# A change to a kernel

A Trainium2 kernel in raw Bass. Each change is traced through the code before it is run; then its result is given, and at the end why.

## The inputs

From the reference program:

~~~python
D_MODEL = 1024
BATCH = 1
SEQ = 256
DEPTH = 1
HG_HEADS = 8
HG_KEY_DIM = 128
HG_VAL_DIM = D_MODEL // HG_HEADS
HG_KEY = HG_HEADS * HG_KEY_DIM
HG_VAL = HG_HEADS * HG_VAL_DIM
HG_CHUNK = 64
SG_GROUPS = 8
SG_GROUP_DIM = 64
SG_WIDTH = SG_GROUPS * SG_GROUP_DIM
SG_CHUNK = 128
FFN_HIDDEN = ((8 * D_MODEL // 3 + 255) // 256) * 256
PLE_DIM = 256
EPS = 1e-6
IN_SPLITS = (HG_KEY, HG_KEY, HG_KEY, HG_VAL, HG_VAL, SG_WIDTH, SG_WIDTH, D_MODEL, D_MODEL)
N_IN = HG_KEY * 3 + HG_VAL * 2 + SG_WIDTH * 2 + D_MODEL * 2
DEPTH_2 = 2
N_MIXERS = 2
FOURIER_GROUPS = 4
FOURIER_GROUP_DIM = D_MODEL // FOURIER_GROUPS
RET_HEADS = 4
RET_QK_DIM = D_MODEL // RET_HEADS
RET_V_DIM = 2 * RET_QK_DIM
RET_CHUNK = 128
ROPE_BASE = 10000.0
D_FF = -(-8 * D_MODEL // (3 * 256)) * 256
_drawn_inputs = setup_inputs
def setup_inputs(seed=0):
    out = dict(first_inputs(seed))
    for name, value in second_inputs(seed + 1).items():
        if name != "x":
            out[name + "_2"] = value
    return out
def setup_inputs(seed=0):
    import zlib
    import numpy as np
    out = dict(_drawn_inputs(seed))
    spreads = {}
    factors = {'sg_b': 2.684,
     'sg_ln_b': 5.742,
     'b_ada_2': 6.359,
     'norm_mix_g_2': 8.0,
     'norm_ffn_g_2': 8.0,
     'final_norm_g_2': 2.824,
     'b_ada_final_2': 4.281}
    for name, (base, spread) in spreads.items():
        noise = np.random.default_rng([zlib.crc32(name.encode()), seed]).standard_normal(out[name].shape)
        drawn = base * np.exp(spread * noise) if base else spread * noise
        out[name] = __import__('jax').numpy.asarray(drawn.astype(out[name].dtype))
    for name, factor in factors.items():
        out[name] = (out[name] * factor).astype(out[name].dtype)
    return out
~~~

## The kernel

This version passes the check below. Parts that the changes do not touch are left out, as marked.

~~~python
from contextlib import ExitStack
import concourse.bass as bass
from concourse import mybir
F32 = mybir.dt.float32
F32R = mybir.dt.float32r
U8 = mybir.dt.uint8
ALU = mybir.AluOpType
ACT = mybir.ActivationFunctionType
AX = mybir.AxisListType
P = 128
S = 256
TT = S // P
# ... lines 13 to 17 left out
HEADS = 8
HH = HEADS // 2
# ... lines 20 to 28 left out
STAGES = [("zu", 2), ("zv", 2), ("qa", 2), ("fa", 2), ("ba", 2), ("zi", 4), ("zg", 4),
          ("qb", 2), ("fb", 2), ("bb", 2), ("ga", 4), ("gb", 4), ("wb", 2), ("wa", 4),
# ... lines 31 to 40 left out
BANKS = 4
# ... lines 42 to 72 left out
def plan_psum():
    use, u = {}, 0
    for name, n in [("zu", 1), ("zv", 1), ("qa", 1), ("fa", 1), ("ba", 1), ("zi", 2), ("zg", 2),
                    ("qb", 1), ("fb", 1), ("bb", 1), ("ga", 2), ("gb", 2), ("wb", 2), ("wa", 2),
# ... lines 77 to 82 left out
    table = [("norm0", 4, "split"), ("rstd", 1, "rows_read"), ("sgu", 2, "sgu_read"), ("pa", 16, "p_copied"),
             ("offa", 2, "off_copied"), ("pva", 2, "pv_read"), ("tb", 2, "split"), ("pb", 16, "p_copied"),
# ... lines 85 to 90 left out
             ("norm4", 4, "norm"), ("sc", 4, "sc_read"), ("rows2", 2, "row_copied"),
# ... lines 92 to 108 left out
USE, JOB, RELEASE, SPLIT = plan_psum()
def tile_job(name, t, half=0):
# ... lines 111 to 126 left out
def program(nc, stream, x, pT, cols, rows, sg_wT, masks, ident, dft, rot, decay, out):
    with ExitStack() as ctx:
        base = (nc.sbuf_base + 255) // 256 * 256
        def sb(name, kb, shape, dt=F32):
            return nc.alloc_sbuf_tensor_at(name, shape, dt, offset=int(base + kb * 1024))
# ... lines 132 to 139 left out
        ones_r = sb("ones", 172.53125, [P, P], F32R)
        ones = ones_r[:].bitcast(F32)
# ... lines 142 to 154 left out
        ga = sb("ga", 156, [P, TT, D])
        gb = sb("gb", 193.25, [P, TT, D])
        vv = sb("vv", 164, [P, TT, D])
        zg = sb("zg", 185.25, [P, TT, D])
        hgrow = sb("hgrow", 201.25, [P, 2, 512])
        msk = sb("msk", 205.25, [P, 8, P], U8)
        sgw = sb("sgw", 185.25, [P, HEADS, P])
        vg = sb("vg", 189.25, [P, TT, 512])
        lnrow = sb("lnrow", 193.25, [P, 2, 512])
        qf = sb("qf", 112, [P, HH, S])
        qb = sb("qb", 116, [P, HH, S])
        kf = sb("kf", 120, [P, HH, S])
        kb = sb("kb", 124, [P, HH, S])
        tf = sb("tf", 128, [P, HH, S])
# ... lines 169 to 174 stand in the diff
        mskf = sb("mskf", 88, [P, 8, P])
        osq = sb("osq", 88, [P, TT, 512])
        on = sb("on", 92, [P, TT, 512])
        prow = sb("prow", 185.25, [P, 2, D])
        praw = sb("praw", 193.25, [P, 2, S])
        pt = [sb("pt_hi", 195.25, [P, 2, S], F32R), sb("pt_lo", 197.25, [P, 2, S], F32R)]
        dg = [sb("dg_hi", 88, [P, KT, P], F32R), sb("dg_lo", 92, [P, KT, P], F32R)]
        dgb = [sb("dgb_hi", 185.25, [P, KT, P], F32R), sb("dgb_lo", 189.25, [P, KT, P], F32R)]
        modr = sb("modr", 174.3125, [P, 2, KT], F32R)
        prod = sb("prod", 92, [P, 2, TT, 256])
        csr = sb("csr", 112, [P, 2, 768])
        cs = [sb("cs_hi", 185.25, [P, 2, 768], F32R), sb("cs_lo", 191.25, [P, 2, 768], F32R)]
        grow = [sb("grow0", 201.25, [P, D]), sb("grow1", 197.25, [P, D])]
        tt = [sb("tt_hi", 112, [P, TT, 4, 2 * HALF], F32R), sb("tt_lo", 134, [P, TT, 4, 2 * HALF], F32R)]
# ... lines 189 to 204 left out
        tp = [ctx.enter_context(nc.psum_tensor(f"tp{i}", [P, 512], F32)) for i in range(BANKS)]
        warm = tp[BANKS - 1]
        sems = {}
        def sem(name):
            if name not in sems:
                sems[name] = ctx.enter_context(nc.semaphore(name))
            return sems[name]
# ... lines 212 to 223 left out
        evac = [sem("evac0"), sem("evac1")]
        tp_done = sem("tp_done")
# ... lines 226 to 241 left out
        x_again = [sem("x_again0"), sem("x_again1")]
        prow_in = sem("prow_in")
        p_in = sem("p_in")
        dft_in = sem("dft_in")
        rot_in = sem("rot_in")
        decay_in = sem("decay_in")
        out_done = sem("out_done")
        out_ready = sem("out_ready")
        fin_done = sem("fin_done")
        last_half = sem("last_half")
        consts = sem("consts")
        zg_done = sem("zg_done")
        step = sem("step")
        a_step = sem("a_step")
        lb_e = sem("lb_e")
# ... lines 257 to 262 stand in the diff
        hg_tot = sem("hg_tot")
        pv_sq = sem("pv_sq")
        a_out = sem("a_out")
        b_out = sem("b_out")
        merged = sem("merged")
        silu_done = sem("silu_done")
        pt_hi = sem("pt_hi")
        pt_done = sem("pt_done")
        sig_done = sem("sig_done")
        cs_hi = sem("cs_hi")
        cs_done = sem("cs_done")
        dg_done = sem("dg_done")
        rot_done = sem("rot_done")
        mix_done = sem("mix_done")
        mix_hi = sem("mix_hi")
# ... lines 278 to 291 left out
        def wait_evac(eng, use):
            eng.wait_ge(evac[use % 2], use // 2 + 1)
# ... lines 294 to 316 left out
        def _(pool):
# ... lines 318 to 337 left out
            pool.wait_ge(tp_done, JOB["ta"] + 4)
            pool.dma_start(prow[:].rearrange("p a b -> p (a b)"),
                           rows[2:4, :].rearrange("(o a) b -> o (a b)", o=1).to_broadcast([P, 2 * D])).then_inc(prow_in, 16)
            for t in range(TT):
                pool.wait_ge(tp_done, JOB["tm"] + 2 * t + 2)
# ... lines 343 to 351 left out
            pool.wait_ge(tp_done, JOB["rows1"] + 2)
# ... lines 353 to 359 left out
        def _(pe):
# ... lines 361 to 368 left out
            def claim(k):
                if k >= BANKS:
                    name, value = RELEASE[k - BANKS]
                    pe.wait_ge(sem(name), value)
# ... lines 373 to 467 left out
            def outer_by_pieces(w, n, use, src, before, after):
# ... lines 469 to 507 left out
                for c in range(n - 4, n):
                    part(c, 1, 768, D, tp[BANKS - 1][:, 0:256], n - 4).then_inc(w_used, 1)
            def tiles(a):
                return lambda part, k, t: a[part][:, k, t * P:(t + 1) * P]
            def turn(k, srcs):
                claim(k)
                for n, a in enumerate(srcs):
                    mm = pe.transpose(tp[k % BANKS][:, n * P:(n + 1) * P], a, idn[:, 0:P])
                mm.then_inc(tp_done, 1)
# ... lines 517 to 532 left out
            def gate_rows(name, n_done, dg=dg):
                pe.wait_ge(dg_done, n_done)
                for half in range(2):
                    k = JOB[name] + half
                    claim(k)
                    for part in range(2):
                        mm = pe.matmul(tp[k % BANKS][:], ones_r[:],
                                       dg[part][:, 4 * half:4 * half + 4, :].rearrange("p a b -> p (a b)"),
                                       start=(part == 0), stop=(part == 1))
                    mm.then_inc(tp_done, 1)
# ... lines 543 to 559 left out
                    outer_by_pieces(W0[name], GROUPS, USE[name], tiles(gt), before, after)
            def embed():
                pe.wait_ge(pt_done, 1)
                w = W0["ple"]
                wait_chunk(w)
                for n in range(4):
                    t, half = n // 2, n % 2
                    claim(JOB["ple"] + n)
                    for k in range(2):
                        for m, (a, b) in enumerate([(1, 0), (0, 0), (0, 1)]):
                            mm = pe.matmul(tp[(JOB["ple"] + n) % BANKS][:], pt[a][:, k, t * P:(t + 1) * P],
                                           wsp[b][:, w % WS, k * D + half * 512:k * D + half * 512 + 512],
                                           start=(k == 0 and m == 0), stop=(k == 1 and m == 2))
                    mm.then_inc(tp_done, 1)
                claim_pair(USE["ffn0"])
# ... lines 575 to 585 stand in the diff
                        for hd in range(HH):
                            mm = pe.matmul(tp[k % BANKS][:, hd * P:(hd + 1) * P], sk[:, hd, s * P:(s + 1) * P],
                                           sq[:, hd, s * P:(s + 1) * P], start=True, stop=True)
                        mm.then_inc(tp_done, 1)
            def across(half):
                pe.wait_ge(hg_qupd, 8 * half + 8)
                pe.wait_ge(hg_kupd, 7 * half + 7)
                job = JOB["offa" if half == 0 else "offb"]
                for s in range(2):
                    k = job + s
                    claim(k)
                    ks, qs = (kf, qf) if s == 0 else (kb, qb)
                    for hd in range(HH):
                        mm = pe.matmul(tp[k % BANKS][:, hd * P:(hd + 1) * P], ks[:, hd, s * P:(s + 1) * P],
                                       qs[:, hd, (1 - s) * P:(2 - s) * P], start=True, stop=True)
                    mm.then_inc(tp_done, 1)
            def values(half):
                pe.wait_ge(sem("p_copied"), 16 * half + 16)
                pe.wait_ge(sem("off_copied"), 2 * half + 2)
                for t in range(TT):
                    k = JOB["pva" if half == 0 else "pvb"] + t
                    claim(k)
                    for hd in range(HH):
                        for s in range(2):
                            mm = pe.matmul(tp[k % BANKS][:, hd * P:(hd + 1) * P], at[:, s, hd, t * P:(t + 1) * P],
                                           vv[:, s, (HH * half + hd) * P:(HH * half + hd + 1) * P],
                                           start=(s == 0), stop=(s == 1))
                    mm.then_inc(tp_done, 1)
# ... lines 614 to 707 left out
            for name in ("qa", "fa", "ba"):
                for c in range(2):
                    if name == "qa" and c == 0:
                        claim_pair(USE["qa"])
                        first_feat(W0["qa"], USE["qa"])
                    else:
                        feat(W0[name] + c, USE[name], c)
                    if name == "ba" and c == 0:
                        pe.wait_ge(ln_done, 2)
                        pe.wait_ge(sgu_in, 48)
                        for t in range(TT):
                            k = JOB["sgu"] + t
                            claim(k)
                            for gr in range(8):
                                mm = pe.matmul(tp[k % BANKS][:, gr * 64:(gr + 1) * 64], sgw[:, gr, :],
                                               vg[:, t, gr * 64:(gr + 1) * 64], start=True, stop=True)
                            mm.then_inc(tp_done, 1)
            levels(0, "zi")
            for n, name in enumerate(("qb", "fb", "bb")):
                for c in range(2):
# ... lines 728 to 730 left out
                    if n == 1 and c == 1:
                        pe.wait_ge(b_out, 2)
# ... lines 733 to 759 left out
            def features(name, t, normed):
                for gr in range(4):
# ... lines 762 to 764 left out
                    claim(k)
                    for d in range(2):
                        for n, (a, b) in enumerate(passes(ht, cs)):
                            mm = pe.matmul(tp[k % BANKS][:, 0:2 * HALF].rearrange("p (a b) -> p a b", a=2),
# ... lines 769 to 771 left out
                    mm.then_inc(tp_done, 1)
# ... lines 773 to 804 left out
            for c in range(4):
# ... lines 806 to 808 left out
                if c:
                    for hd in ((), (0,), (1, 2), (3,))[c]:
                        k = JOB["sc"] + hd
                        claim(k)
                        for s in range(2):
                            for d in range(2):
                                mm = pe.matmul(tp[k % BANKS][:, s * S:(s + 1) * S], kr[:, hd, d, s * P:(s + 1) * P],
                                               qr[:, hd, d, :], start=(d == 0), stop=(d == 1))
                        mm.then_inc(tp_done, 1)
# ... lines 818 to 822 left out
            for c in range(8):
# ... lines 824 to 828 left out
                if c < RH:
                    for t in range(TT):
                        k = JOB["av"] + 2 * c + t
                        claim(k)
                        for s in range(2):
                            for n, (a, b) in enumerate([(ar_lo, vr_hi[:, s, c * RV:(c + 1) * RV]),
                                                        (ar_hi, vr_hi[:, s, c * RV:(c + 1) * RV]), (ar_hi, vr_lo[c][:, s, :])]):
                                mm = pe.matmul(tp[k % BANKS][:], a[:, c, s, t * P:(t + 1) * P], b,
                                               start=(s == 0 and n == 0), stop=(s == 1 and n == 2))
                        mm.then_inc(tp_done, 1)
# ... lines 839 to 848 left out
        def _(act):
            sc = nc.scalar
            act.dma_start(idn[:], ident).then_inc(idn_in, 16)
            act.dma_start(col[:], cols).then_inc(col_in, 16)
            def split_hi(w):
# ... lines 854 to 859 left out
                sc.activation(w_hi[:, w % WS, :], raw[:, n % RAW, :], ACT.Copy).then_inc(hi_done, 1)
# ... lines 861 to 864 left out
            def evacuate(dst, use, func, scale=1.0, last=True):
                ins = sc.activation(dst, pair[use % 2][:], func, scale=scale)
                if last:
                    ins.then_inc(evac[use % 2], 1)
            def hi(k, dst, src=None):
                if src is None:
                    at_least(act, tp_done, k + 1)
                    src = tp[k % BANKS][:]
                sc.activation(dst, src, ACT.Copy).then_inc(t_hi, 1)
            def norm_squares(q, t, n_x):
                act.wait_ge(x_ready, n_x) if n_x else act.wait_ge(x_in[t], 16)
                sc.activation(xn[:, t, :], xres[:, t, :], ACT.Square, accum_out=st[:, q, 0, 0:1]).then_inc(ss_done, 1)
            def norm_scaled(name, t, scale, shift, dst, half=1):
                k = tile_job(name, t, half)
                act.wait_ge(tp_done, k + 1)
                if k in SPLIT:
                    at_least(act, lo_done, SPLIT[k] - 1)
                for m in range(4):
                    f = 4 * half + m
                    ins = sc.activation(dst[:, m * P:(m + 1) * P], tp[k % BANKS][:, m * P:(m + 1) * P], ACT.Identity,
# ... lines 885 to 897 left out
                norm_hi(name, t, 1)
            def post_squares(q, t, w, use, halves):
                if t == 0:
                    act.wait_ge(half_ready, halves)
                else:
                    pair_ready(w)
                sc.activation(xn[:, t, :].rearrange("p (a b) -> p a b", a=2), pair[(use + t) % 2][:], ACT.Square,
                              accum_out=st[:, q, 0, 0:1]).then_inc(ss_done, 1)
            def turned(k, dst, q, t):
                hi(k, dst[0][:, 4 * q:4 * q + 4, t * P:(t + 1) * P], _four(tp[k % BANKS][:], k))
            def turned_tile(name, dst, t):
                for q in range(2):
                    turned(JOB[name] + 2 * t + q, dst, q, t)
            def _four(a, k):
                act.wait_ge(tp_done, k + 1)
# ... lines 913 to 928 stand in the diff
                sc.activation(v[5][:, :, 1, :], v[3][:, :, 1, :], ACT.Copy).then_inc(hg_staged, 1)
            def across(half):
                for s in range(2):
                    k = JOB["offa" if half == 0 else "offb"] + s
                    act.wait_ge(tp_done, k + 1)
                    if half:
                        act.wait_ge(tp_done, JOB["pva"] + 2)
                    sc.activation(at[:, s, :, (1 - s) * P:(2 - s) * P], tp[k % BANKS][:].rearrange("p (a b) -> p a b", a=HH),
                                  ACT.Copy).then_inc(sem("off_copied"), 1)
            def value_squares(half):
                for t in range(TT):
                    k = JOB["pva" if half == 0 else "pvb"] + t
                    act.wait_ge(tp_done, k + 1)
                    if half:
                        act.wait_ge(a_out, 2)
                    sc.activation(osq[:, t, :], tp[k % BANKS][:], ACT.Square).then_inc(pv_sq, 1)
            def hidden_his(jobs, j):
                k = JOB[jobs] + j
                hi(k, gt[0][:, 2 * j:2 * j + 2, :], _two(tp[k % BANKS][:], k))
            def ffn(name, jobs):
                w, use = W0[name], USE[name]
                for j in range(GROUPS):
                    pair_ready(w + 2 * j + 1)
                    if j >= 2:
                        act.wait_ge(tp_done, JOB[jobs] + j - 1)
                    sc.activation(prod[:, j % 2, :, :], pair[(use + j) % 2][:, :, 0:256], ACT.Silu).then_inc(silu_done, 1)
# ... lines 955 to 958 left out
            def _two(a, k):
                act.wait_ge(tp_done, k + 1)
                return a.rearrange("p (a b) -> p a b", a=2)
            def gate_rows(name, row):
                for half in range(2):
                    k = JOB[name] + half
                    act.wait_ge(tp_done, k + 1)
                    sc.activation(row[:, half * 512:(half + 1) * 512], tp[k % BANKS][:], ACT.Copy).then_inc(sem("row_copied"), 1)
            def hi_piece(w, q):
                act.wait_ge((first_in, next_in)[w][q], 16)
                sc.activation(w_hi[:, w, q * 512:(q + 1) * 512], raw[:, w, q * 512:(q + 1) * 512],
                              ACT.Copy).then_inc(hi_done, 1)
            def scaled_hi(t, half):
                k = tile_job("norm0", t, half)
                act.wait_ge(tp_done, k + 1)
                for m in range(4):
                    f = 4 * half + m
                    ins = sc.activation(hx[0][:, f, t * P:(t + 1) * P], tp[k % BANKS][:, m * P:(m + 1) * P], ACT.Identity,
# ... lines 977 to 980 left out
            def scaled_gelu(dst, use):
                act.wait_ge(rstd_done, RQ["norm0"] + 2)
                for t in range(TT):
                    ins = sc.activation(dst[:, t, :], pair[use % 2][:, t, :], ACT.Gelu, scale=st[:, RQ["norm0"] + t, 2, 0:1])
                ins.then_inc(evac[use % 2], 1)
# ... lines 986 to 1002 left out
            sc.activation(lbt[:, 1, :], lbt[:, 0, :], ACT.Exp).then_inc(lb_e, 1)
            act.wait_ge(sem("rows_read"), 1)
            sc.activation(ht[0][:], xg[:], ACT.Copy).then_inc(hn_hi, 1)
# ... lines 1006 to 1009 left out
            pair_ready(3)
            scaled_gelu(vg, USE["zv"])
            tick(3)
            def head_gates(half):
                q, f, b = ("qa", "fa", "ba") if half == 0 else ("qb", "fb", "bb")
                tick(W0[q])
                if half:
                    act.wait_ge(tp_done, JOB["offa"] + 2)
                    across(0)
                pair_ready(W0[q] + 1)
                as4 = "p a (b s) -> p (a b) s"
                sc.activation(qf[:], pair[USE[q] % 2][:].rearrange(as4, b=2), ACT.Silu).then_inc(evac[USE[q] % 2], 1)
                if half == 0:
                    act.wait_ge(crow_in, 16)
                    sc.activation(crow[:], crow[:], ACT.Silu).then_inc(ca_done, 1)
# ... lines 1025 to 1031 stand in the diff
                sc.activation(kf[:], pair[USE[f] % 2][:].rearrange(as4, b=2), ACT.Sigmoid, scale=-1.0).then_inc(evac[USE[f] % 2], 1)
                tick(W0[f] + 1)
                tick(W0[b])
                if half:
                    for t in range(TT):
                        hi(JOB["tb"] + t, bt[0][:, t, :])
# ... lines 1038 to 1043 stand in the diff
                tick(w - 3)
                tick(w - 2)
                for half in range(2):
                    norm_scaled(name, 0, scale, shift, hb[:, tile_job(name, 0, half) % 2, :], half)
                    norm_hi(name, 0, half)
                tick(w - 1)
                norm_squares(q + 1, 1, n_x + 1)
                tick(w)
                norm_his(name, 1, scale, shift)
            def gated_chunks(half, name0, plan):
                for lv in range(8):
                    w = W0[name0] + lv
                    if lv % 2 == 1:
                        pair_ready(w)
                        dst, func = plan[lv // 2]
                        use = USE[name0] + lv // 2
                        evacuate(dst, use, func)
                    tick(w)
                    if lv < 7:
                        stage_level(half, lv + 1)
            head_gates(0)
            gated_chunks(0, "zi", [(vv[:, :, 0:512], ACT.Copy), (vv[:, :, 512:1024], ACT.Copy),
                                   (zg[:, :, 0:512], ACT.Silu), (zg[:, :, 512:1024], ACT.Silu)])
            head_gates(1)
            gated_chunks(1, "ga", [(ga[:, :, 0:512], ACT.Sigmoid), (ga[:, :, 512:1024], ACT.Sigmoid),
                                   (gb[:, :, 0:512], ACT.Sigmoid), (gb[:, :, 512:1024], ACT.Sigmoid)])
            across(1)
            value_squares(1)
            tick(W0["wb"])
            turned_tile("ta", gt, 0)
            tick(W0["wb"] + 1)
            turned_tile("ta", gt, 1)
            tick(W0["wa"])
            turned_tile("tm", ht, 0)
# ... lines 1078 to 1082 left out
            def embedded(n):
                k = JOB["ple"] + n
                act.wait_ge(tp_done, k + 1)
                sc.activation(plex[:, n // 2, n % 2 * 512:(n % 2 + 1) * 512], tp[k % BANKS][:],
                              ACT.Copy).then_inc(sem("ple_read"), 1)
# ... lines 1088 to 1091 left out
            sc.activation(pt[0][:], praw[:], ACT.Copy).then_inc(pt_hi, 1)
# ... lines 1093 to 1121 left out
            sc.activation(cs[0][:], csr[:], ACT.Copy).then_inc(cs_hi, 1)
            w = W0["pleg"] + 3
            def dft_his(name, t, groups):
                for gr in groups:
                    k = JOB[name] + gr
                    act.wait_ge(tp_done, k + 1)
                    hi(k, tt[0][:, t, gr, :], tp[k % BANKS][:, 0:2 * HALF])
            for t in range(TT):
# ... lines 1130 to 1133 left out
                sc.activation(gsig[:, t, :].rearrange("p (a b) -> p a b", a=2), pair[(USE["pleg"] + t) % 2][:],
                              ACT.Sigmoid).then_inc(evac[(USE["pleg"] + t) % 2], 1)
# ... lines 1136 to 1147 left out
            def mix_his(groups):
                for gr in groups:
                    act.wait_ge(mix_done, gr + 1)
                    sc.activation(ht[0][:, 2 * gr:2 * gr + 2, :], mixed(gr).rearrange("p (a b) -> p a b", a=2),
                                  ACT.Copy).then_inc(mix_hi, 1)
# ... lines 1153 to 1165 left out
            def values(name, gr):
# ... lines 1167 to 1169 left out
                sc.activation(vr_hi[:, :, gr * RV:(gr + 1) * RV], pair[(USE[name] + c) % 2][:], ACT.Copy).then_inc(v_hi, 1)
# ... lines 1171 to 1175 left out
            def score_his(heads):
                for hd in heads:
                    act.wait_ge(sem("sc_read"), hd + 1)
                    sc.activation(ar_hi[:, hd, :, :], dt[:, hd, :, :], ACT.Copy).then_inc(ar_his, 1)
# ... lines 1180 to 1213 left out
            for n, (a, b) in enumerate(LAST):
                act.wait_ge(x_ready, 14 + n)
                sc.activation(xn[:, 1, a:b], xres[:, 1, a:b], ACT.Square,
                              accum_out=st[:, RQ["norm6"] + 1, 0, n:n + 1]).then_inc(ss_done, 1)
        @block.vector
        def _(dve):
            v = nc.vector
            steps = [0]
            def link(ins):
                steps[0] += 1
                ins.then_inc(step, 1)
                dve.wait_ge(step, steps[0])
            def as_f32(a):
                return a.bitcast(F32)
            whi32 = as_f32(w_hi[:])
            ht32, gt32, tt32 = as_f32(ht[0][:]), as_f32(gt[0][:]), as_f32(tt[0][:])
            def split_lo(w):
# ... lines 1231 to 1234 left out
                v.tensor_tensor(w_lo[:, w % WS, :], raw[:, n % RAW, :], whi32[:, w % WS, :],
                                ALU.subtract).then_inc(raw_done, 1)
            def ada(a):
                n = AT_RAW["a", a]
                wait_landed(dve, n)
                for half in range(2):
                    src = raw[:, n % RAW, half * D:(half + 1) * D]
                    ins = v.scalar_tensor_tensor(out=src, in0=src, scalar=1.0, in1=crow[:], op0=ALU.mult, op1=ALU.mult,
# ... lines 1243 to 1253 left out
            def mean(q):
                dve.wait_ge(ss_done, SS[q])
                v.tensor_scalar(st[:, q, 1, 0:1], st[:, q, 0, 0:1], 1.0 / D, EPS, ALU.mult, ALU.add).then_inc(ms_done, 1)
# ... lines 1257 to 1266 left out
            def scaled(name, t, scale, shift, dst, half=0):
                k = tile_job(name, t, half)
                dve.wait_ge(tp_done, k + 1)
                if k in SPLIT:
                    at_least(dve, lo_done, SPLIT[k] - 1)
                for m in range(4):
                    f = 4 * half + m
                    ins = v.tensor_scalar(dst[:, m * P:(m + 1) * P], tp[k % BANKS][:, m * P:(m + 1) * P],
                                          scale[:, f:f + 1], None if shift is None else shift[:, f:f + 1],
                                          ALU.mult, *(() if shift is None else (ALU.add,)))
                ins.then_inc(sem(RELEASE[k][0]), 1)
            def norm_lo(name, t, half):
# ... lines 1279 to 1281 left out
                v.tensor_tensor(ht[1][where], hb[:, k % 2, :].rearrange("p (k s) -> p k s", k=4), ht32[where],
                                ALU.subtract).then_inc(lo_done, 1)
# ... lines 1284 to 1291 left out
            def lo(k, dst, hi32, src):
                at_least(dve, t_hi, SPLIT[k] + 1)
                v.tensor_tensor(dst, src, hi32, ALU.subtract).then_inc(lo_done, 1)
            def turned(k, dst, hi32, q, t):
                where = (slice(None), slice(4 * q, 4 * q + 4), slice(t * P, (t + 1) * P))
                lo(k, dst[1][where], hi32[where], tp[k % BANKS][:].rearrange("p (k s) -> p k s", k=4))
# ... lines 1298 to 1300 left out
            def post(q, t, use, row):
                mean_square(q)
                p = (use + t) % 2
                v.scalar_tensor_tensor(out=two(xn[:, t, :]), in0=pair[p][:], scalar=st[:, q, 2, 0:1], in1=two(row),
                                       op0=ALU.mult, op1=ALU.mult).then_inc(evac[p], 1)
                wait_evac(dve, use + t)
                v.tensor_tensor(xres[:, t, :], xres[:, t, :], xn[:, t, :], ALU.add).then_inc(x_ready, 1)
            def gated_post(t, use, w, halves, row, rows):
# ... lines 1309 to 1311 left out
                v.tensor_tensor(two(xn[:, t, :]), pair[p][:], two(row), ALU.mult).then_inc(evac[p], 1)
                wait_evac(dve, use + t)
                v.tensor_tensor(xres[:, t, :], xres[:, t, :], xn[:, t, :], ALU.add).then_inc(x_ready, 1)
            def mod_columns(a, b, used):
                dve.wait_ge(raw_done, pieces_done(AT_RAW["a", used - 1]))
                link(v.tensor_tensor(mod[:, a:b], mod[:, a:b], colv("b_ada", a, b - a), ALU.add))
            def mod_scale(n, at_col, gain):
                link(v.scalar_tensor_tensor(out=moda[:, n, :], in0=mod[:, at_col:at_col + 8], scalar=1.0, in1=gain,
                                            op0=ALU.add, op1=ALU.mult))
            diagonals = [0]
            def gate_diagonals(gate, read=None, dg=dg):
                if read is not None:
                    dve.wait_ge(tp_done, read)
                at_least(dve, dg_done, diagonals[0])
                diagonals[0] += 1
                link(v.tensor_copy(modr[:, 0, :], gate))
                link(v.tensor_tensor(modr[:, 1, :], gate, as_f32(modr[:, 0, :]), ALU.subtract))
                for part in range(2):
                    ins = v.tensor_tensor(dg[part][:], idn[:, 0:P].unsqueeze(1).to_broadcast([P, KT, P]),
                                          as_f32(modr[:, part, :]).unsqueeze(2).to_broadcast([P, KT, P]), ALU.mult)
                ins.then_inc(dg_done, 1)
            def hidden_los(jobs, j):
                k = JOB[jobs] + j
                lo(k, gt[1][:, 2 * j:2 * j + 2, :], gt32[:, 2 * j:2 * j + 2, :], tp[k % BANKS][:].rearrange("p (a b) -> p a b", a=2))
            def ffn(name, jobs):
                w, use = W0[name], USE[name]
                for j in range(GROUPS):
                    dve.wait_ge(silu_done, GROUPS * int(name[-1]) + j + 1)
                    v.tensor_tensor(prod[:, j % 2, :, :], prod[:, j % 2, :, :], pair[(use + j) % 2][:, :, 256:512],
                                    ALU.mult).then_inc(evac[(use + j) % 2], 1)
# ... lines 1342 to 1347 left out
            def head_gates(half, read_banks):
                q, f, b = ("qa", "fa", "ba") if half == 0 else ("qb", "fb", "bb")
                def keys(d, name, kx):
                    wait_evac(dve, USE[name])
                    for hd in range(HH):
                        n = 8 * d + HH * half + hd
                        ins = v.tensor_scalar(kx[:, hd, :], kx[:, hd, :], lbt[:, 0, n:n + 1], None, ALU.mult)
                    return ins
                def gates(d, fx):
                    for hd in range(HH):
                        n = 8 * d + HH * half + hd
                        ins = v.tensor_scalar(fx[:, hd, :], fx[:, hd, :], lbt[:, 0, n:n + 1], lbt[:, 4, n:n + 1],
                                              ALU.mult, ALU.add)
                    link(ins)
                    link(v.tensor_scalar(fx[:], fx[:], TINY, None, ALU.max))
                tick(W0[f])
                keys(0, f, kf)
                gates(0, tf)
                tick(W0[f] + 1)
                read_banks()
                tick(W0[b])
# ... lines 1369 to 1377 stand in the diff
            def query_updates(half, lv):
                h = 1 << (lv - 1)
                nb = HH * S // (2 * h)
                qa, qc, fa, fc = [a[:].rearrange("p a (b two h) -> p (a b) two h", two=2, h=h) for a in (qf, qb, tf, tb)]
                dve.wait_ge(hg_qupd, 8 * half + lv)
                dve.wait_ge(hg_staged, 8 * half + lv + 1)
                if lv > 1:
                    dve.wait_ge(hg_tot, 6 * half + lv - 1)
                v.tensor_tensor(qa[:, :, 1, :], qa[:, :, 1, :], fa[:, :, 0, 0:1].to_broadcast([P, nb, h]), ALU.mult)
                v.tensor_tensor(qc[:, :, 0, :], qc[:, :, 0, :], fc[:, :, 1, 0:1].to_broadcast([P, nb, h]),
                                ALU.mult).then_inc(hg_qupd, 1)
            def key_updates(half, lv):
                h = 1 << (lv - 1)
                nb = HH * S // (2 * h)
                ka, kc, fa, fc = [a[:].rearrange("p a (b two h) -> p (a b) two h", two=2, h=h) for a in (kf, kb, tf, tb)]
                dve.wait_ge(hg_staged, 8 * half + lv + 1)
# ... lines 1394 to 1403 left out
            def take_scores(half, lv):
                for s in range(2):
                    k = JOB["pa" if half == 0 else "pb"] + 2 * lv + s
                    dve.wait_ge(tp_done, k + 1)
                    n = RELEASE[k][1]
                    if n > 2:
                        dve.wait_ge(sem("p_copied"), n - 2)
                    v.copy_predicated(at[:, s, :, s * P:(s + 1) * P], msk[:, lv:lv + 1, :].to_broadcast([P, HH, P]),
                                      tp[k % BANKS][:].rearrange("p (a b) -> p a b", a=HH)).then_inc(sem("p_copied"), 1)
            def head_squares(half, t):
                q = RQ["pva" if half == 0 else "pvb"] + t
                dve.wait_ge(pv_sq, 2 * half + t + 1)
                link(v.tensor_reduce(st[:, q, 0, :], osq[:, t, :].rearrange("p (a b) -> p a b", a=HH), AX.X, ALU.add))
                v.tensor_scalar(st[:, q, 1, :], st[:, q, 0, :], 1.0 / P, EPS, ALU.mult, ALU.add).then_inc(ms_done, 1)
            def head_outputs(half, t):
# ... lines 1419 to 1422 left out
                v.tensor_tensor(on[:, t, :].rearrange("p (a b) -> p a b", a=HH),
                                tp[k % BANKS][:].rearrange("p (a b) -> p a b", a=HH),
                                st[:, q, 2, :].unsqueeze(2).to_broadcast([P, HH, P]), ALU.mult).then_inc(sem("pv_read"), 1)
# ... lines 1426 to 1429 left out
            def lo_piece(w, q):
                part = slice(q * 512, (q + 1) * 512)
                dve.wait_ge(hi_done, PIECES * w + q + 1)
                v.tensor_tensor(w_lo[:, w, part], raw[:, w, part], whi32[:, w, part], ALU.subtract).then_inc(raw_done, 1)
            hx32 = as_f32(hx[0][:])
            def raw_lo(t, half):
                k = tile_job("norm0", t, half)
                first = k == JOB["norm0"]
                bank = pair[USE["zv"] % 2][:, 0, :] if first else tp[k % BANKS]
# ... lines 1439 to 1442 left out
                for m in range(4):
# ... lines 1444 to 1446 left out
                    ins = v.scalar_tensor_tensor(out=hx[1][:, f, tk], in0=bank[:, m * P:(m + 1) * P], scalar=mix_pre(f),
                                                 in1=hx32[:, f, tk], op0=ALU.mult, op1=ALU.subtract)
# ... lines 1449 to 1462 left out
            link(v.tensor_tensor(xg[:], hx32, as_f32(hx[1][:]), ALU.add))
# ... lines 1464 to 1467 left out
            v.tensor_tensor(lbt[:, 0, :], gamma, gamma, ALU.subtract).then_inc(lb_e, 1)
# ... lines 1469 to 1474 left out
            dve.wait_ge(tp_done, k + 1)
            v.tensor_tensor(xg[:], xg[:], tp[k % BANKS][:, 0:S].unsqueeze(1).to_broadcast([P, KT, S]),
# ... lines 1477 to 1479 left out
            v.tensor_tensor(ht[1][:], xg[:], ht32[:], ALU.subtract).then_inc(hn_done, 1)
            dve.wait_ge(lb_e, 2)
            link(v.reciprocal(lbt[:, 2, :], lbt[:, 1, :]))
            link(v.tensor_tensor(lbt[:, 3, :], lbt[:, 1, :], lbt[:, 2, :], ALU.mult))
            link(v.tensor_tensor(lbt[:, 4, :], lbt[:, 3, :], lbt[:, 3, :], ALU.subtract))
            link(v.tensor_scalar(lbt[:, 0, :], lbt[:, 4, :], -1.0, 1.0, ALU.mult, ALU.add))
# ... lines 1486 to 1489 left out
            for t in range(TT):
                link(v.bn_stats(bn[:, t, :], vg[:, t, :]))
                link(v.bn_aggr(mv[:, t, :], bn[:, t, :]))
                q = RQ["ln"] + t
                v.tensor_scalar(st[:, q, 1, 0:1], mv[:, t, 1:2], EPS, None, ALU.add).then_inc(ms_done, 1)
                dve.wait_ge(rstd_done, q + 1)
                link(v.tensor_scalar(vg[:, t, :], vg[:, t, :], mv[:, t, 0:1], st[:, q, 2, 0:1], ALU.subtract, ALU.mult))
                link(v.tensor_tensor(vg[:, t, :], vg[:, t, :], lnrow[:, 0, :], ALU.mult))
                v.tensor_tensor(vg[:, t, :], vg[:, t, :], lnrow[:, 1, :], ALU.add).then_inc(ln_done, 1)
                tick(3 + t)
            tick(5)
            def gate_positions():
                for t in range(TT):
                    k = JOB["sgu"] + t
                    dve.wait_ge(tp_done, k + 1)
                    v.tensor_tensor(vg[:, t, :].rearrange("p (a b) -> p a b", a=8), tp[k % BANKS][:].rearrange("p (a b) -> p a b", a=8),
                                    colv("sg_b", 0, 8).unsqueeze(2).to_broadcast([P, 8, 64]), ALU.add).then_inc(sem("sgu_read"), 1)
            def gate_u():
                for t in range(TT):
                    dve.wait_ge(sem("sgu_read"), t + 1)
                    v.tensor_tensor(u[:, t, :], u[:, t, :], vg[:, t, :], ALU.mult).then_inc(b_out, 1)
            dve.wait_ge(hg_in, 32)
            link(v.tensor_copy(msk[:], mskf[:]))
            dve.wait_ge(ca_done, 1)
# ... lines 1514 to 1526 stand in the diff
            tick(W0["qb"])
            dve.wait_ge(hg_in, 32)
            for half in range(2):
                wait_evac(dve, USE["zg"] + half)
                z = zg[:, :, half * 512:(half + 1) * 512]
                v.tensor_tensor(z, z, hgrow[:, half:half + 1, :].to_broadcast([P, TT, 512]), ALU.mult).then_inc(zg_done, 1)
            tick(W0["qb"] + 1)
            for t in range(TT):
                head_squares(0, t)
            for t in range(TT):
                head_outputs(0, t)
            def turned_b():
                for t in range(TT):
                    k = JOB["tb"] + t
                    lo(k, bt[1][:, t, :], as_f32(bt[0][:, t, :]), tp[k % BANKS][:])
            head_gates(1, turned_b)
            levels(1, "ga")
            def gated_b(t):
                ready(USE["wb"], t, W0["wb"] + 1, 1)
                wait_evac(dve, USE["gb"] + 1)
                v.tensor_tensor(two(gb[:, t, :]), two(gb[:, t, :]), pair[(USE["wb"] + t) % 2][:],
                                ALU.mult).then_inc(evac[(USE["wb"] + t) % 2], 1)
            def merge(t):
                ready(USE["wa"], t, W0["wa"] + 3, 2)
                p = (USE["wa"] + t) % 2
                v.tensor_tensor(two(ga[:, t, :]), two(ga[:, t, :]), pair[p][:], ALU.mult).then_inc(evac[p], 1)
                wait_evac(dve, USE["wa"] + t)
                v.tensor_tensor(ga[:, t, :], ga[:, t, :], gb[:, t, :], ALU.add).then_inc(merged, 1)
# ... lines 1555 to 1582 left out
            v.tensor_tensor(pt[1][:], praw[:], as_f32(pt[0][:]), ALU.subtract).then_inc(pt_done, 1)
# ... lines 1584 to 1614 left out
            v.tensor_tensor(cs[1][:], csr[:], as_f32(cs[0][:]), ALU.subtract).then_inc(cs_done, 1)
            w = W0["pleg"] + 3
            def dft_los(name, t, groups):
                for gr in groups:
                    k = JOB[name] + gr
                    lo(k, tt[1][:, t, gr, :], tt32[:, t, gr, :], tp[k % BANKS][:, 0:2 * HALF])
            for t in range(TT):
                wait_evac(dve, USE["pleg"] + t)
                dve.wait_ge(sem("ple_read"), 2 * t + 2)
                link(v.tensor_tensor(xn[:, t, :], plex[:, t, :], gsig[:, t, :], ALU.mult))
                if t:
                    dft_los("dft1", 0, (0,))
                v.tensor_tensor(xres[:, t, :], xres[:, t, :], xn[:, t, :], ALU.add).then_inc(x_ready, 1)
# ... lines 1628 to 1642 left out
            def mix_los(groups):
                for gr in groups:
                    dve.wait_ge(mix_hi, gr + 1)
                    v.tensor_tensor(ht[1][:, 2 * gr:2 * gr + 2, :], mixed(gr).rearrange("p (a b) -> p a b", a=2),
                                    ht32[:, 2 * gr:2 * gr + 2, :], ALU.subtract).then_inc(mix_lo, 1)
# ... lines 1648 to 1677 left out
            vr32 = as_f32(vr_hi[:])
            def value_los(name, gr):
                use = USE[name] + gr % 2
                dve.wait_ge(v_hi, gr + 1)
                v.tensor_tensor(vr_lo[gr][:], pair[use % 2][:], vr32[:, :, gr * RV:(gr + 1) * RV],
                                ALU.subtract).then_inc(evac[use % 2], 1)
# ... lines 1684 to 1688 left out
            for n, name in enumerate(("rq", "rk")):
                dst = qr if n == 0 else kr
                for m in range(2):
# ... lines 1692 to 1698 left out
                    v.tensor_tensor(rab[:, 1, :, :], src, rt[:, 1:2, :].to_broadcast([P, 4, S]), ALU.mult).then_inc(evac[use % 2], 1)
                    wait_evac(dve, use)
                    c, d = [rab[:, y, :, :].rearrange("p (a x) s -> p a x s", x=2) for y in range(2)]
                    v.tensor_tensor(dst[:, 2 * m:2 * m + 2, 0, :], c[:, :, 0, :], d[:, :, 1, :], ALU.subtract)
                    v.tensor_tensor(dst[:, 2 * m:2 * m + 2, 1, :], d[:, :, 0, :], c[:, :, 1, :], ALU.add).then_inc(rot_done, 1)
# ... lines 1704 to 1707 left out
            ar32 = as_f32(ar_hi[:])
            def score_los(heads):
                for hd in heads:
                    dve.wait_ge(ar_his, hd + 1)
                    v.tensor_tensor(ar_lo[:, hd, :, :], dt[:, hd, :, :], ar32[:, hd, :, :], ALU.subtract).then_inc(ar_done, 1)
            for c in range(4):
                for hd in ((), (0,), (1, 2), (3,))[c]:
                    k = JOB["sc"] + hd
                    dve.wait_ge(tp_done, k + 1)
                    v.tensor_tensor(dt[:, hd, :, :], tp[k % BANKS][:].rearrange("p (a b) -> p a b", a=2), dt[:, hd, :, :],
# ... lines 1718 to 1726 left out
            def gated_head(hd):
                dve.wait_ge(sem("av_read"), 2 * hd + 2)
                wait_evac(dve, USE["rg"] + hd)
                for t in range(TT):
                    z = gg[:, t, hd * RV:(hd + 1) * RV]
                    ins = v.tensor_tensor(z, z, yr[t][:, hd * RV:(hd + 1) * RV], ALU.mult)
# ... lines 1733 to 1737 left out
            for c in range(5):
# ... lines 1739 to 1741 left out
                if c < RH:
                    for t in range(TT):
                        k, q = JOB["av"] + 2 * c + t, RQ["av"] + 2 * c + t
                        dve.wait_ge(tp_done, k + 1)
                        link(v.bn_stats(bn[:, t, :], tp[k % BANKS][:]))
                        link(v.bn_aggr(mv[:, t, :], bn[:, t, :]))
                        v.tensor_scalar(st[:, q, 1, 0:1], mv[:, t, 1:2], EPS, None, ALU.add).then_inc(ms_done, 1)
                    for t in range(TT):
                        k, q = JOB["av"] + 2 * c + t, RQ["av"] + 2 * c + t
                        dve.wait_ge(rstd_done, q + 1)
                        v.tensor_scalar(yr[t][:, c * RV:(c + 1) * RV], tp[k % BANKS][:], mv[:, t, 0:1], st[:, q, 2, 0:1],
                                        ALU.subtract, ALU.mult).then_inc(sem("av_read"), 1)
# ... lines 1754 to 1785 left out
            def shifted(t, part):
                q = RQ["norm6"] + t
                return v.scalar_tensor_tensor(out=outb[:, t, part], in0=outb[:, t, part], scalar=st[:, q, 2, 0:1],
                                              in1=grow[0][:, part], op0=ALU.mult, op1=ALU.add)
# ... lines 1790 to 1798 left out
            for n, (a, b) in enumerate(LAST):
                final = n == len(LAST) - 1
                dve.wait_ge(w_used, w + GROUPS) if final else dve.wait_ge(last_half, n + 1)
                bank = tp[BANKS - 1][:, 0:256] if final else pair[use % 2][:, n, 0:b - a]
                link(v.tensor_tensor(xn[:, 1, a:b], bank, grow[1][:, a:b], ALU.mult))
                v.tensor_tensor(xres[:, 1, a:b], xres[:, 1, a:b], xn[:, 1, a:b], ALU.add).then_inc(x_ready, 1)
# ... lines 1805 to 1807 left out
                if n == 0:
                    link(v.tensor_scalar(st[:, q, 1, 1:2], st[:, q, 0, 0:1], 1.0 / D, EPS, ALU.mult, ALU.add))
                else:
                    c = 0 if final else n + 1
                    ins = v.scalar_tensor_tensor(out=st[:, q, 1, c:c + 1], in0=st[:, q, 0, n:n + 1], scalar=1.0 / D,
                                                 in1=st[:, q, 1, n:n + 1], op0=ALU.mult, op1=ALU.add)
                    ins.then_inc(ms_done, 1) if final else link(ins)
                if n == 1:
                    rest = slice(*LAST[2])
                    link(v.tensor_tensor(xn[:, 1, rest], pair[use % 2][:, 1, 256:512], grow[1][:, rest], ALU.mult))
                    link(v.tensor_tensor(xres[:, 1, rest], xres[:, 1, rest], xn[:, 1, rest], ALU.add))
# ... lines 1819 to 1861 left out
    for half, h in enumerate("ab"):
# ... lines 1863 to 1878 left out
    for lv in range(7):
# ... lines 1880 to 1911 left out
~~~

## The check

Each version is built for the chip and then run in the instruction-level simulator with its race detector on. The run must end, and the outputs must be finite and agree with the reference within bounds. A version can fail by a data race, a semaphore race, a deadlock, NaN or inf, wrong values, a read of memory that it has not written, or a refusal by the build. The simulator fills memory that was never written with NaN and refuses most reads of bytes that still belong to an earlier tile.

## Change 1, to the kernel above

~~~diff
--- before.py
+++ after.py
@@ -169,6 +169,7 @@
         tb = sb("tb", 132, [P, HH, S])
         sq = sb("sq", 136, [P, HH, S])
         sk = sb("sk", 140, [P, HH, S])
+        qk = [sb("qk_hi", 88, [P, HH, S], F32R), sb("qk_lo", 92, [P, HH, S], F32R)]
         at = sb("at", 144, [P, 2, HH, S])
         u = sb("u", 152, [P, TT, 512])
         bt = [sb("bt_hi", 181.25, [P, TT, 512], F32R), sb("bt_lo", 152, [P, TT, 512], F32R)]
@@ -257,6 +258,7 @@
         ca_done = sem("ca_done")
         ln_done = sem("ln_done")
         hg_sk0 = sem("hg_sk0")
+        hg_qk = sem("hg_qk")
         hg_staged = sem("hg_staged")
         hg_qupd = sem("hg_qupd")
         hg_kupd = sem("hg_kupd")
@@ -575,11 +577,21 @@
                 pe.matmul(pair[USE["ffn0"] % 2][:, 0, 0:16], ones[:], ones[:, 0:16], start=True, stop=True).then_inc(w_used, 1)
             def levels(half, name):
                 job = JOB["pa" if half == 0 else "pb"]
+                def own():
+                    pe.wait_ge(hg_qk, half + 1)
+                    for s in range(2):
+                        claim(job + s)
+                        for n in range(2):
+                            mm = pe.matmul(tp[(job + s) % BANKS][:], ones_r[:], qk[n][:, :, s * P:(s + 1) * P],
+                                           start=(n == 0), stop=(n == 1))
+                        mm.then_inc(tp_done, 1)
                 for lv in range(8):
                     wide_chunk(W0[name] + lv, USE[name] + lv // 2, lv % 2)
+                    if lv == 0:
+                        continue
+                    if lv == 1:
+                        own()
                     pe.wait_ge(hg_staged, 8 * half + lv + 1)
-                    if lv == 0:
-                        pe.wait_ge(hg_sk0, half + 1)
                     for s in range(2):
                         k = job + 2 * lv + s
                         claim(k)
@@ -913,16 +925,19 @@
                 return a.rearrange("p (k s) -> p k s", k=4)
             def stage_level(half, lv):
                 if lv == 0:
-                    if half:
-                        act.wait_ge(tp_done, JOB["pa"] + 16)
-                    act.wait_ge(evac[USE["qa" if half == 0 else "qb"] % 2], USE["qa" if half == 0 else "qb"] // 2 + 1)
-                    sc.activation(sq[:], qf[:], ACT.Copy).then_inc(hg_staged, 1)
+                    act.wait_ge(hg_sk0, half + 1)
+                    sc.activation(qk[0][:], sk[:], ACT.Copy).then_inc(hg_staged, 1)
                     return
                 h = 1 << (lv - 1)
                 v = [a[:].rearrange("p a (b two h) -> p (a b) two h", two=2, h=h) for a in (qf, qb, kf, kb, sq, sk)]
                 act.wait_ge(hg_qupd, 8 * half + lv)
                 at_least(act, hg_kupd, 7 * half + lv - 1)
-                act.wait_ge(tp_done, JOB["pa" if half == 0 else "pb"] + 2 * lv)
+                if lv > 1:
+                    act.wait_ge(tp_done, JOB["pa" if half == 0 else "pb"] + 2 * lv)
+                else:
+                    act.wait_ge(hg_qk, half + 1)
+                    if half:
+                        act.wait_ge(tp_done, JOB["pa"] + 16)
                 sc.activation(v[4][:, :, 1, :], v[0][:, :, 1, :], ACT.Copy)
                 sc.activation(v[4][:, :, 0, :], v[1][:, :, 0, :], ACT.Copy)
                 sc.activation(v[5][:, :, 0, :], v[2][:, :, 0, :], ACT.Copy)
@@ -1025,7 +1040,6 @@
                 tick(W0[q] + 1)
                 if half:
                     value_squares(0)
-                stage_level(half, 0)
                 tick(W0[f])
                 pair_ready(W0[f] + 1)
                 sc.activation(tf[:], pair[USE[f] % 2][:].rearrange(as4, b=2), ACT.Sigmoid)
@@ -1038,6 +1052,7 @@
                 pair_ready(W0[b] + 1)
                 sc.activation(tb[:], pair[USE[b] % 2][:].rearrange(as4, b=2), ACT.Sigmoid)
                 sc.activation(kb[:], pair[USE[b] % 2][:].rearrange(as4, b=2), ACT.Sigmoid, scale=-1.0).then_inc(evac[USE[b] % 2], 1)
+                stage_level(half, 0)
                 tick(W0[b] + 1)
             def boundary(w, q, name, n_x, scale, shift):
                 norm_squares(q, 0, n_x)
@@ -1369,9 +1384,11 @@
                 link(keys(1, b, kb))
                 if half:
                     dve.wait_ge(tp_done, JOB["pa"] + 16)
-                v.tensor_tensor(sk[:], kf[:], kb[:], ALU.add).then_inc(hg_sk0, 1)
+                link(v.tensor_tensor(sk[:], kf[:], kb[:], ALU.add))
+                v.tensor_tensor(sk[:], sk[:], qf[:], ALU.mult).then_inc(hg_sk0, 1)
                 gates(1, tb)
                 dve.wait_ge(hg_staged, 8 * half + 1)
+                v.tensor_tensor(qk[1][:], sk[:], as_f32(qk[0][:]), ALU.subtract).then_inc(hg_qk, 1)
                 link(v.tensor_tensor(qb[:], qf[:], tb[:], ALU.mult))
                 v.tensor_tensor(qf[:], qf[:], tf[:], ALU.mult).then_inc(hg_qupd, 1)
                 tick(W0[b] + 1)
@@ -1514,13 +1531,16 @@
             head_gates(0, gate_positions)
             def levels(half, name):
                 for lv in range(8):
-                    take_scores(half, lv)
+                    if lv == 1:
+                        take_scores(half, 0)
+                    if lv:
+                        take_scores(half, lv)
                     if 0 < lv < 7:
                         totals(half, lv)
                     if lv < 7:
                         query_updates(half, lv + 1)
                         key_updates(half, lv + 1)
-                    if half == 0 and lv == 0:
+                    if half == 0 and lv == 7:
                         gate_u()
                     tick(W0[name] + lv)
             levels(0, "zi")
~~~

### Trace

1. The hunks, in order.
- H1: new SBUF pair `qk` (F32R, [P, HH, S], 4 KiB each) at 88 and 92 KiB.
- H2: new semaphore `hg_qk`.
- H3: PE `levels` drops the level-0 score matmuls and the `hg_sk0` wait. It adds `own()` at lv 1: wait `hg_qk`, then `ones_r` × `qk[n]` into banks `job`, `job+1`.
- H4: ACT `stage_level(half, 0)` now waits `hg_sk0` and writes `qk[0]` from `sk`. Level 1 waits `hg_qk` instead of `tp_done >= job+2`.
- H5, H6: `stage_level(half, 0)` moves to after the `kb` Sigmoid.
- H7: DVE multiplies `sk` by `qf`, and writes `qk[1]` with `hg_qk` +1.
- H8: `take_scores(half, 0)` moves to lv 1, and `gate_u()` moves from lv 0 to lv 7.

2. Values. The old level 0 gave `out[key, query] = sum_d sk[d,key]*sq[d,query]` with `sq = qf`. The new one gives `out[m, (hd, j)] = sum_d (kf+kb)[d,j]*qf[d,j]` for every m. These match on the diagonal m = j. The lines that build the masks are left out. A level 0 with summed keys `kf+kb` and no decay, and the name `own`, fit a diagonal mask. The hi and lo parts are summed by `start=(n == 0), stop=(n == 1)`. No printed line makes the values wrong.

3. Legality. The moving operand is 4×128 = 512 columns, and the output is 512 fp32, one bank. Both operands are F32R SBUF. ACT writes F32R `qk[0]` from SBUF, and DVE writes F32R `qk[1]` from two SBUF inputs that start at partition 0. All are legal for engine and memory.

4. Counts. `tp_done` still gets 16 increments per half: 2 in `own()` and 14 in lv 1..7, in job order. `hg_staged` gets 1 at level 0, so it still reaches 8 per half. `p_copied` gets 16, `hg_sk0` and `hg_qk` get 1 each. The constants `16 * half + 16` and `8 * half + 8` hold.

5. Deadlock around levels 0 and 1, half 0.
- DVE: `hg_sk0`=1, then waits `hg_staged >= 1`. ACT supplies it after `hg_sk0`.
- DVE: `hg_qk`=1, `hg_qupd`=1, and at lv 0 `query_updates(0, 1)` keeps its wait on `hg_staged >= 2`.
- ACT `stage_level(0, 1)` needs `hg_qupd >= 1` and `hg_qk >= 1`, both already given.
- PE: chunk 0, chunk 1, `own()`, `hg_staged >= 2`, then jobs pa+2 and pa+3.
- With BANKS = 4, `claim(pa)` and `claim(pa+1)` need releases two jobs before `sgu`. `claim(pa+2)` needs `sgu_read >= 1`, given in DVE `head_gates`. `claim(pa+4)` needs `p_copied >= 1`, given at DVE lv 1.
- `gate_u` at lv 7 gives `b_out`=2. PE waits for it only in the `fb` chunk, after `levels(0, "zi")`.

The body of `tick` is left out. The printed waits form no cycle.

6. `sk` and `sq` reuse. Does ACT level 1 overwrite `sk` before it is read? Its readers are ACT's own `qk[0]` copy and DVE's subtract. The subtract carries `hg_qk`, and it was issued after `hg_staged`, so `act.wait_ge(hg_qk, half + 1)` covers both. For half 1, the writes to `sq` and `sk` follow `tp_done >= JOB["pa"] + 16` on both engines. `sq` is now first written at level 1, both halves `[:, :, 0]` and `[:, :, 1]`, so it is fully written before PE reads it.

7. The new DVE read of `qf`. The Silu increments `evac[USE[q] % 2]`. The use table gives zu 0, zv 1, qa 2, fa 3, ba 4. `keys(1, b, kb)` waits `evac0 >= 3`, which includes the qa increment on the same semaphore. For half 1 the uses are qb 9, fb 10, bb 11, again the same parity. DVE's subtract reads `sk` after `hg_staged`, which follows `hg_sk0`. Both reads are ordered.

8. `gate_u` delay. It reads `vg` (189.25 to 193.25 KiB), which lies inside `zg` (185.25 to 193.25 KiB). Who writes `zg`, and when?
- `plan[2]` is `zg[:, :, 0:512]`, evacuated by ACT at lv 5. `plan[3]` is `zg[:, :, 512:1024]`, evacuated at lv 7.
- A `zg` row t is 1024 fp32 = 4 KiB. Row 1 spans 189.25 to 193.25 KiB.
- `zg[:, 1, 0:512]` is 189.25 to 191.25 KiB, which is `vg[:, 0, :]`. `zg[:, 1, 512:1024]` is `vg[:, 1, :]`.

Before the change, `gate_u` ran at DVE lv 0. Later DVE work raised `hg_qupd`, which ACT awaited in `stage_level` before lv 5, so the read came first.

9. The new order. ACT at lv 5 runs `evacuate(zg[:, :, 0:512], ...)`, then `stage_level(0, 6)` (`hg_staged`=7), and at lv 6 `stage_level(0, 7)` (`hg_staged`=8). DVE at lv 6 waits `hg_staged >= 8` in `query_updates(0, 7)`, and reaches `gate_u()` at lv 7.

So `v.tensor_tensor(u[:, 0, :], u[:, 0, :], vg[:, 0, :], ...)` reads bytes that ACT has already overwritten under the name `zg`, on every schedule. The evacuation increments `evac`, while `hg_staged` rides on later instructions of the same strict-FIFO ACT queue. The t = 0 read therefore sees Silu(zg) data instead of the gated `vg`.

10. The t = 1 read. ACT's lv 7 evacuation into `vg[:, 1, :]` bytes waits `pair_ready(w)` for chunk 7. DVE's `gate_u` waits `tp_done >= pa+16` through `take_scores(0, 7)`, and `sgu_read`. Neither engine waits for the other: DVE waits on `evac` for zg only afterwards, and ACT has no `b_out` wait here. This write and read are unordered. ACT can evacuate once chunk 7 ends, which PE issues before jobs pa+14 and pa+15. The evacuation likely starts before either `gate_u` instruction.

11. Aliases of `qk`. `mskf` (88 to 92 KiB) is read by the linked `tensor_copy(msk, mskf)` before DVE `head_gates`, so before `hg_sk0`. `osq` (88 KiB) is written in `value_squares(0)` after pva jobs, which follow `own()`. For half 1, `qk[0]` follows `hg_sk0`=2, after `head_squares(0, t)`. `qk[1]` overwrites `on` (92 KiB). The readers of `on` are in lines left out.

12. Weighing. The fault lies in `gate_u` at lv 7, where `vg` is read after `zg` has taken its bytes. The t = 0 instruction comes first, and its overwrite at lv 5 precedes it on every schedule through the `hg_staged` chain. The bytes it reads under the name `vg` hold `zg`'s data, which the simulator should refuse. The unordered pair at t = 1 comes one instruction later, and wrong values would show only at the end. A race report is the alternative if the detector does not count the lv 5 write as ordered, or if aliased raw tensors are not tracked by name. The forecast is a refused read of bytes that belong to another tile.

Verdict before the run: it reads memory that it has not written, or goes out of bounds (chance of passing: 2 in 100).

### Result

The version read memory that it had not written, or went out of bounds.

~~~text
RuntimeError: Attempt to read data for sbuf tensor vg_81 (id: 38) accessed memory that's potentially conflicting with
  - zg_77 (line 131, 
~~~

## Trying a fix

Steps 8 and 9 found it: the message's `vg_81` (id 38) is the `vg` operand of `gate_u`, and `zg_77` the tensor evacuated over it; line 131, where the message is cut, belongs to `zg_77`. The line at fault is `if half == 0 and lv == 7:`.

~~~diff
--- before.py
+++ after.py
@@ -1541,5 +1541,5 @@
                         query_updates(half, lv + 1)
                         key_updates(half, lv + 1)
-                    if half == 0 and lv == 7:
+                    if half == 0 and lv == 0:
                         gate_u()
                     tick(W0[name] + lv)
~~~

At lv 0, both `gate_u` reads precede `query_updates(0, 5)`, whose `hg_qupd` ACT awaits before the lv 5 evacuation, so `zg` comes after `vg`. `sgu_read` already stands at 2, so no new wait can block, and no count changes. The remaining risk is what the early stop hid: left-out tenants of 88 to 96 KiB under `qk`, and the level-0 mask being diagonal. Both look likely to hold. Chance of passing: 85 in 100.

The patched version passed the check.

The run confirms that `gate_u()` at lv 0 cures the refused read, and that the rest of the change agrees with the reference; the patched version was not run on a chip. It gives up one part of the change, the delay of `gate_u()` to lv 7. No extra wait is added. The tenants of 88 to 96 KiB and the diagonal mask were guesses at left-out lines, named only as risks. The reason given for the patch names the wrong update: before the lv 5 evacuation ACT has awaited `hg_qupd >= 5`, in `stage_level(0, 5)`, and `query_updates(0, 4)` gives that count; the count from `query_updates(0, 5)` is awaited only after that evacuation. The order still holds, since both `gate_u` reads precede `query_updates(0, 4)` as well.

## Why change 1 failed

The deciding rule is the simulator's, stated with the check: most reads, under the old name, of bytes that have passed to another tensor are refused, and this one was. Before the change no semaphore named for `vg` protected it. `gate_u()` ran ahead of later DVE updates in the same queue, and ACT awaited their `hg_qupd` counts before it evacuated `zg`.

The code settles the chip: `u[:, 0, :]` would be multiplied by Silu values of `zg`, giving wrong output.

The trace in hindsight. Steps 8 and 9 decided it.

Step 2 inferred a diagonal level-0 mask from left-out lines, and step 5 rested on the unprinted body of `tick`. The patched version keeps the new level 0 and passes, which settles these doubts for the simulator only. Step 11 left open the readers of `on`; the passing run bears on that in the same way.

The result settles step 12's doubt: aliased raw tensors are tracked by name. Step 10's unordered t = 1 read never showed in a run. In the patched version it is closed, since both `gate_u` reads precede `query_updates(0, 4)`, whose count ACT awaits before the lv 5 evacuation, and the lv 7 evacuation comes later on ACT's queue.

To carry over. When a read of a hand-placed SBUF tensor is moved later, list every tensor whose offsets overlap it, row by row, and check that each write under another name that must come after the read still waits for it, since the earlier order may have come from an unrelated semaphore chain.
